# A change to a kernel

A Trainium2 kernel in raw Bass. Each change is traced through the code before it is run; then its result is given, and at the end why.

## The inputs

From the reference program:

~~~python
D_MODEL = 1024
BATCH = 1
SEQ = 2048
DEPTH = 1
POOL_WINDOWS = (2, 4, 8, 16)
POOL_GROUPS = 4
POOL_GROUP_DIM = D_MODEL // 8
POOL_WIDTH = POOL_GROUPS * POOL_GROUP_DIM
HEAD_DIM = 64
ATT_PATTERNS = ((128, 1), (512, 4), (2048, 16))
HEADS_PER_GROUP = 4
N_ATT_HEADS = HEADS_PER_GROUP * len(ATT_PATTERNS)
ATT_WIDTH = N_ATT_HEADS * HEAD_DIM
ATT_OUT_WIDTH = HEADS_PER_GROUP * HEAD_DIM
ALIBI_MAX_BIAS = 8.0
ATT_BLOCK = 128
IN_WIDTH = POOL_WIDTH + 3 * ATT_WIDTH + 2 * D_MODEL
N_EXPERT_GROUPS = 4
EXPERTS_PER_GROUP = 8
N_EXPERTS = N_EXPERT_GROUPS * EXPERTS_PER_GROUP
EXPERT_TOPK = 2
D_EXPERT = D_MODEL // 2
MOE_BLOCK = 128
RMS_EPS = 1e-6
kernel_name = 'hybrid_pool_dilated_attn_hmoe_block'
_drawn_inputs = setup_inputs
def setup_inputs(seed: int = 0) -> dict:
    key = jax.random.key(seed)
    ks = jax.random.split(key, 24)
    f32 = jnp.float32
    L, D = DEPTH, D_MODEL
    def nrm(k, shape, scale):
        return jax.random.normal(k, shape, f32) * scale
    return {
        'x': nrm(ks[0], (BATCH, SEQ, D), 1.0),
        'c': nrm(ks[1], (BATCH, D), 1.0),
        'w_ada': nrm(ks[2], (L, D, 6 * D), 0.5 * D ** -0.5),
        'b_ada': nrm(ks[3], (L, 6 * D), 0.02),
        'g_pre_mix': 1.0 + nrm(ks[4], (L, D), 0.02),
        'g_post_mix': 1.0 + nrm(ks[5], (L, D), 0.02),
        'g_pre_ffn': 1.0 + nrm(ks[6], (L, D), 0.02),
        'g_post_ffn': 1.0 + nrm(ks[7], (L, D), 0.02),
        'w_in': nrm(ks[8], (L, D, IN_WIDTH), D ** -0.5),
        'w_pool_group': nrm(ks[9], (L, POOL_GROUPS, POOL_GROUP_DIM, POOL_GROUP_DIM), POOL_GROUP_DIM ** -0.5),
        'pool_scale': 1.0 + nrm(ks[10], (L, POOL_WIDTH), 0.02),
        'w_branch_pool': nrm(ks[11], (L, POOL_WIDTH, D), POOL_WIDTH ** -0.5),
        'w_branch_att': nrm(ks[12], (L, ATT_OUT_WIDTH, D), ATT_OUT_WIDTH ** -0.5),
        'w_out': nrm(ks[13], (L, D, D), D ** -0.5),
        'w_group_router': nrm(ks[14], (L, D, N_EXPERT_GROUPS), D ** -0.5),
        'b_group_router': nrm(ks[15], (L, N_EXPERT_GROUPS), 0.01),
        'w_expert_router': nrm(ks[16], (L, D, N_EXPERTS), D ** -0.5),
        'b_expert_router': nrm(ks[17], (L, N_EXPERTS), 0.01),
        'w_exp_gate': nrm(ks[18], (L, N_EXPERTS, D, D_EXPERT), D ** -0.5),
        'w_exp_up': nrm(ks[19], (L, N_EXPERTS, D, D_EXPERT), D ** -0.5),
        'w_exp_down': nrm(ks[20], (L, N_EXPERTS, D_EXPERT, D), D_EXPERT ** -0.5),
    }
def setup_inputs(seed=0):
    import zlib
    import numpy as np
    out = dict(_drawn_inputs(seed))
    spreads = {}
    factors = {'g_post_ffn': 8.0, 'b_group_router': 4.119, 'b_expert_router': 3.374}
    for name, (base, spread) in spreads.items():
        noise = np.random.default_rng([zlib.crc32(name.encode()), seed]).standard_normal(out[name].shape)
        drawn = base * np.exp(spread * noise) if base else spread * noise
        out[name] = jnp.asarray(drawn.astype(out[name].dtype))
    for name, factor in factors.items():
        out[name] = (out[name] * factor).astype(out[name].dtype)
    return out
~~~

## The kernel

This version passes the check below. Parts that the changes do not touch are left out, as marked.

~~~python
from contextlib import ExitStack
import concourse.bass as bass
from concourse import mybir
P = 128
D = 1024
SEQ = 2048
KD = D // P
TILES = SEQ // P
TG = SEQ // 512
POOL_WINDOWS = (2, 4, 8, 16)
POOL_TILES = len(POOL_WINDOWS)
HEADS = 12
# ... lines 13 to 19 left out
DE = 512
KE = DE // P
NB = 64
SUM_TILES = 20
NR = EG + NE
ADA_PAIR, ROW_PAIR, CUT_PAIR, ZERO_PAIR, QK_PAIR = 2, 11, 12, 14, 15
KP_MIX = POOL_TILES + 2
EARLY_K = 5
CUT, CUT_RAW = 512, 4
# ... lines 29 to 35 left out
ds = bass.ds
class Chain:
    def __init__(self, eng, sem):
        self.eng, self.sem, self.at, self.n = eng, sem, 0, 0
    def link(self, ins):
        self.n += 1
        ins.then_inc(self.sem, 1)
        self.eng.wait_ge(self.sem, self.at + self.n)
    def turn(self, at):
        self.at, self.n = at, 0
class Scope:
# ... lines 47 to 49 left out
    def sb(self, name, shape, dt=F32):
        return self.ctx.enter_context(self.nc.sbuf_tensor(f"{self.name}_{name}", shape, dt))
    def ps(self, name, shape, dt=F32):
        return self.ctx.enter_context(self.nc.psum_tensor(f"{self.name}_{name}", shape, dt))
    def sem(self, name):
        self.sems.append(self.nc.alloc_semaphore(f"{self.name}_{name}"))
        return self.sems[-1]
# ... lines 57 to 59 left out
def project(nc, x, c, g_pre_mix, ident, w_in, w_ada, h_hi, h_lo, proj, b_ada, gains, mod_dram, y_sum, w_branch_pool, w_branch_att, w_out,
            branch_cut, out_cut, first_qk):
    COLS, RING, XBUF, G = 2 * D, 3, 8, 2
    GROUPS, QUARTERS, WIDE = TILES // G, 4, G * P
    FIRST_GATE = GATE_TILE // 2
    X_FIRST, HALF = 3, KD // 2
    assert IN_TILES // 2 - FIRST_GATE == KD
    with ExitStack() as ctx:
# ... lines 68 to 86 left out
        summed = [s.sem(f"summed{i}") for i in range(2)]
# ... lines 88 to 93 left out
        ada_rows, ada_cols = s.sb("rows", [3 * KD, P]), s.sb("cols", [P, 3 * KD])
        shift, scale = s.sb("shift", [P, KD]), s.sb("scale", [P, KD])
        eps = s.sb("eps", [P, 1])
        ms, root, rstd = s.sb("ms", [P, TILES]), s.sb("root", [P, TILES]), s.sb("rstd", [P, TILES])
        c_loaded, rows_loaded = s.sem("c_loaded"), s.sem("rows_loaded")
        chunk_loaded = [s.sem(f"chunk_loaded{r}") for r in range(RING)]
# ... lines 100 to 115 left out
        def chunk(k):
            r = k % RING
# ... lines 118 to 121 left out
        def x_landed(eng, t):
            eng.wait_ge(x_loaded[t % XBUF], 16 * (t // XBUF + 1))
# ... lines 124 to 129 left out
        def later_rows(n):
            t, cols = n * CUT // D, ds(n * CUT % D, CUT)
            if t < POOL_TILES:
                return w_branch_pool[0, ds(t * P, P), cols]
            return w_branch_att[0, ds((t - POOL_TILES) * P, P), cols] if t < KP_MIX else w_out[0, ds((t - KP_MIX) * P, P), cols]
        def later_cut(n, part):
            t, cols = n * CUT // D, ds(n * CUT % D, CUT)
            return branch_cut[part, ds(t * P, P), cols] if t < KP_MIX else out_cut[part, ds((t - KP_MIX) * P, P), cols]
# ... lines 138 to 141 left out
        with nc.Block() as block:
            @block.sync
            def _(sp):
# ... lines 145 to 158 left out
                for k in range(KD):
                    if k >= RING:
                        sp.wait_ge(chunk_used, k - RING + 1)
                    sp.dma_start(chunk(k), ada[:, k, 0:COLS]).then_inc(chunk_loaded[k % RING], 16)
# ... lines 163 to 171 left out
                for t in range(4, TILES):
# ... lines 173 to 181 left out
                for j in range(1, PAIRS):
# ... lines 183 to 205 left out
                    if j >= ZERO_PAIR:
                        for n in range(4 * (j - ZERO_PAIR), 4 * (j - ZERO_PAIR) + 4):
                            sp.dma_start(y_sum[ds(n * P, P), :], zero).then_inc(sum_zeroed, 16)
# ... lines 209 to 216 left out
            def _(act):
                def weight_high(j, u):
                    act.wait_ge(loaded[u], 16 * j + 16)
                    act.wait_ge(summed[u], TG * j + TG)
                    nc.scalar.activation(w_hi[:, u, :, :], raw[:, u, :, :], ACT.Copy).then_inc(hi_ready[u], 1)
                def mean_square(t):
# ... lines 223 to 225 left out
                    nc.scalar.activation(sq, x_tile(t), ACT.Square, accum_out=ms[:, t:t + 1]).then_inc(squared, 1)
# ... lines 227 to 269 left out
            def _(pe):
                for u in range(2):
                    pe.sem_inc(summed[u], TG)
# ... lines 273 to 278 left out
                def pair_of_tiles(j):
                    for u in range(2):
                        pe.wait_ge(lo_ready[u], j + 1)
                        for tg in range(TG):
                            pe.wait_ge(taken[u], TG * j + tg + 1)
                            for k in range(KD):
                                mm = three(u, tg, k)
                            mm.then_inc(summed[u], 1)
                def turn(step):
# ... lines 288 to 294 left out
                    for k in range(2):
                        for m in range(G):
                            tr = pe.transpose(turn_bank(step)[:, k, ds(m * P, P)], x_tile(G * g + m)[:, ds((2 * q + k) * P, P)],
                                              ident[:, :])
                    tr.then_inc(turned, 1)
                def first_pair(u, tg, first, last):
                    pe.wait_ge(lo_ready[u], 1)
                    pe.wait_ge(h_lo_ready, 2 * tg + 2)
                    for k in range(KD):
                        mm = three(u, tg, k)
                        for step in range(first + (last - first) * k // KD, first + (last - first) * (k + 1) // KD):
                            turn(step)
                    mm.then_inc(summed[u], 1)
                pe.wait_ge(rows_loaded, 32)
                pe.transpose(bias_cols, ada_rows[:, :], ident[0:3 * KD, 0:3 * KD]).then_inc(cols_turned, 1)
# ... lines 310 to 313 left out
                for half in range(2):
                    for m in range(2):
                        for i in range(HALF):
                            mm = pe.matmul(mod_cols(half, m)[:, i:i + 1], mod_acc[:, ds((KD * m + HALF * half + i) * P, P)], ones[:, :],
                                           start=True, stop=True)
                    mm.then_inc(mod_summed, 1)
# ... lines 320 to 344 left out
            def _(dve):
# ... lines 346 to 368 left out
                def add_chunk(k):
                    dve.wait_ge(chunk_loaded[k % RING], 16 * (k // RING + 1))
# ... lines 371 to 415 left out
                def take(j, u, dilation):
                    view = out[:, u, :].rearrange("p (r m) -> p m r", r=dilation)
                    per = 512 // dilation
                    for tg in range(TG):
                        dve.wait_ge(summed[u], TG * j + TG + tg + 1)
# ... lines 421 to 445 left out
                for j in range(first, PAIRS):
# ... lines 447 to 466 left out
                    if j == ROW_PAIR - 1:
                        dve.wait_ge(bias_loaded, 16)
                        for n in range(8):
                            cols = ds(n * 512, 512)
                            dve.wait_ge(row_summed, n + 1)
                            dve.tensor_tensor(mod_row[:, cols], psum[0:1, 0, n % TG, :], mod_row[:, cols], ALU.add).then_inc(row_added, 1)
                        dve.wait_ge(row_added, 8)
def constants(nc, ident):
    with ExitStack() as ctx:
        s = Scope(nc, ctx, "const")
        zeroed, ready = s.sem("zeroed"), s.sem("ready")
        with nc.Block() as block:
            @block.gpsimd
            def _(pool):
                pool.memset(ident[:, :], 0.0).then_inc(zeroed, 1)
                pool.wait_ge(zeroed, 1)
                pool.affine_select(out=ident[:, :], in_=ident[:, :], compare_op=ALU.not_equal, fill=1.0,
# ... lines 484 to 487 left out
def attend(nc, proj, ident, att, branch_cut, w_pool_group, pool_scale, wb_hi, wb_lo, wg, scale, pooled,
           w_group_router, w_expert_router, b_group_router, b_expert_router, wr, rbias, first_qk):
    units = []
    for g, dilation in enumerate(DILATIONS):
        blocks_of_residue = TILES // dilation
        width = P if blocks_of_residue == 1 else 2 * P
        step = 512 // width
        for pair in range(PAIRS_OF_GROUP):
            for b in range(0, TILES, step):
# ... lines 497 to 504 left out
    with ExitStack() as ctx:
        s = Scope(nc, ctx, "att")
        second_qk, v_raw = s.sb("second_qk", [P, 2, SEQ]), s.sb("v_raw", [P, 2, SEQ])
        v = s.sb("v", [P, 2, TILES, P])
# ... lines 509 to 517 left out
        p_turn = s.ps("p_turn", [P, 2, 512])
# ... lines 519 to 532 left out
        def copy_turn(eng, copy, turn, a, dst):
            eng.wait_ge(turned[a], turn + 1)
            copy(dst, p_turn[:, a, :]).then_inc(copied[a], 1)
        def v_dst(q, half, a):
            return v[:, q % 2, ds(8 * half + 4 * a, 4), :].rearrange("p b f -> p (b f)")
        def copy_v(eng, copy, n, a):
            q = pair_of[n]
            if n in v_half_at:
                if q >= 2:
                    eng.wait_ge(weighed, last_of[q - 2] + 1)
                copy_turn(eng, copy, turn_of[n] - 1, a, v_dst(q, v_half_at[n], a))
        def copy_probs(eng, copy, n, a):
            if n >= 2:
                eng.wait_ge(weighed, n - 1)
            copy_turn(eng, copy, turn_of[n], a, probs_dst(n, a))
        with nc.Block() as block:
            @block.sync
            def _(sp):
# ... lines 551 to 568 left out
                for n, (g, pair, b, step, width) in enumerate(units):
# ... lines 570 to 574 left out
                    per = TILES // dilation
# ... lines 576 to 586 left out
            def _(pool):
# ... lines 588 to 601 left out
                for q in range(6):
# ... lines 603 to 605 left out
                    for a in range(2):
                        head = HPG * g + 2 * pair + a
                        slope = 2.0 ** (-8.0 * (head + 1) / HEADS) * DILATIONS[g]
                        src = dist_own if DILATIONS[g] == TILES else dist
                        w = src.shape[1]
# ... lines 611 to 616 left out
            def _(pe):
                def scores(n):
# ... lines 619 to 624 left out
                    for m in range(step):
                        blk = b + m
                        before = max(blk - 1, 0) if width == 2 * P else blk
                        for a in range(2):
                            part = ds(64 * a, 64)
                            if width == 2 * P and blk == 0:
                                for half in range(2):
                                    mm = pe.matmul(p_score[:, n % 2, a, ds(half * P, P)], qk(q, 0)[part, 0:P],
                                                   qk(q, 1)[part, 0:P], start=True, stop=True)
                                continue
                            mm = pe.matmul(p_score[:, n % 2, a, ds(m * width, width)],
                                           qk(q, 0)[part, ds(blk * P, P)],
                                           qk(q, 1)[part, ds(before * P, width)], start=True, stop=True)
                    mm.then_inc(scored, 1)
                def turn(index, tile):
                    for a in range(2):
                        if index:
                            pe.wait_ge(copied[a], index)
                        for m in range(4):
                            tr = pe.transpose(p_turn[:, a, ds(m * P, P)], tile(a, m), ident[:, :])
# ... lines 645 to 653 left out
                def weigh(n):
# ... lines 655 to 661 left out
                    for a in range(2):
                        for m in range(step):
                            for half in range(halves):
                                blk = max(b + m + half + 1 - halves, 0)
                                mm = pe.matmul(p_out[:, n % 2, ds((m * 2 + a) * 64, 64)],
                                               probT[:, n % 2, a, ds((m * halves + half) * P, P)],
                                               v[:, q % 2, blk, ds(64 * a, 64)], start=(half == 0), stop=(half == halves - 1))
                    mm.then_inc(weighed, 1)
# ... lines 670 to 680 left out
            def _(act):
# ... lines 682 to 693 left out
                copy = lambda d, x: nc.scalar.activation(d, x, ACT.Copy)
                exps(0)
                copy_v(act, copy, 0, 0)
                exps(1)
                for n in range(N):
                    copy_probs(act, copy, n, 0)
                    if n + 1 < N:
                        copy_v(act, copy, n + 1, 0)
# ... lines 702 to 704 left out
            def _(dve):
                def soft(n):
# ... lines 707 to 714 left out
                    first = width == P or b % (TILES // DILATIONS[g]) == 0
# ... lines 716 to 747 left out
def out_tile(pe, bank, z_hi, z_lo, t, wo_hi, wo_lo, late_hi, late_lo, k, cols):
    m_hi, m_lo = merged_tile(z_hi, t)[:, k, :], merged_tile(z_lo, t)[:, k, :]
    w_hi, w_lo = (wo_hi[:, k, cols], wo_lo[:, k, cols]) if k < EARLY_K else (late_hi[:, k - EARLY_K, cols], late_lo[:, k - EARLY_K, cols])
    pe.matmul(bank, m_hi, w_hi, start=(k == 0), stop=False)
    pe.matmul(bank, m_hi, w_lo, start=False, stop=False)
    return pe.matmul(bank, m_lo, w_hi, start=False, stop=(k == KD - 1))
def merge(nc, proj, att, ident, w_hi, w_lo, wg, scale, pooled, z_hi, z_lo, out_cut, wo_hi, wo_lo, merged, y):
# ... lines 755 to 758 left out
    DUOS = TILES // 2
    RP, RA, BANKS = 14, 5, 4
    AHEAD = 2
    with ExitStack() as ctx:
# ... lines 763 to 779 left out
        late_loaded = [s.sem(f"late_loaded{k}") for k in range(EARLY_K, KD)]
# ... lines 781 to 787 left out
        p_turn = lambda n: n if n < KD else 2 * n - KD + 1
# ... lines 789 to 799 left out
        with nc.Block() as block:
# ... lines 801 to 860 left out
            def _(pool):
# ... lines 862 to 865 left out
                pool.wait_ge(y_summed, p_turn(UNITS - 1) + 1)
                for k in range(EARLY_K, KD):
                    for i, w in enumerate((w_hi, w_lo)):
                        pool.dma_start(w[:, k - EARLY_K, :], out_cut[i, ds(k * P, P), :]).then_inc(late_loaded[k - EARLY_K], 16)
            @block.tensor
            def _(pe):
# ... lines 872 to 879 left out
                def turn(p):
# ... lines 881 to 883 left out
                    for k in range(KA):
                        for i in range(2):
                            tr = pe.transpose(y[:, 1, ds((p % 2) * 512 + (2 * k + i) * P, P)], o[:, p % 2, i, ds(k * P, P)], ident[:, :])
                    tr.then_inc(o_turned, 1)
                def branch(n, index, k0, k1, in_hi, in_lo):
                    c, d = divmod(n, KD)
                    if index >= BANKS:
                        pe.wait_ge(y_taken, index - BANKS + 1)
                    cols, bank = ds(d * P, P), y_bank(index)
                    for k in range(k0, k1):
                        x_hi, x_lo = in_hi[:, c % 2, k - k0, :], in_lo[:, c % 2, k - k0, :]
                        pe.matmul(bank, w_hi[:, k, cols], x_hi, start=(k == k0), stop=False)
                        pe.matmul(bank, w_hi[:, k, cols], x_lo, start=False, stop=False)
                        mm = pe.matmul(bank, w_lo[:, k, cols], x_hi, start=False, stop=(k == k1 - 1))
                    mm.then_inc(y_summed, 1)
                mix_pooled(0, range(KP))
                for n, phase, d in steps_of_stage():
# ... lines 901 to 904 left out
                    if phase < CHUNKS:
                        if d == 0:
                            pe.wait_ge(z_lo_ready, KP * (phase + 1))
                        branch(n + KD, p_turn(n + KD), 0, KP, z_hi, z_lo)
# ... lines 909 to 916 left out
                for ks in (range(EARLY_K), range(EARLY_K, KD)):
                    for t in range(AHEAD):
                        for half in range(2):
                            cols = ds(half * 512, 512)
                            for k in ks:
                                if k >= EARLY_K:
                                    pe.wait_ge(late_loaded[k - EARLY_K], 32)
                                out_tile(pe, y[:, t, cols], z_hi, z_lo, t, wo_hi, wo_lo, w_hi, w_lo, k, cols)
# ... lines 925 to 966 left out
            def _(dve):
# ... lines 968 to 1002 left out
                def apply_p(n):
                    gate = gate_p[:, n % RP, :]
                    dve.wait_ge(p_gated, n + 1)
                    dve.wait_ge(y_summed, p_turn(n) + 1)
                    dve.tensor_tensor(gate, y_bank(p_turn(n)), gate, ALU.mult).then_inc(y_taken, 1)
# ... lines 1008 to 1033 left out
LAST = TILES - 1
# ... lines 1035 to 1061 left out
    chain.link(dve.tensor_tensor(c["both"][:, tiles, :], pick[:, 0, tiles, :], pick[:, 1, tiles, :], ALU.add))
    for t in range(first, end):
        chain.link(dve.tensor_tensor(c["prefix"][:, t + 1, :], c["prefix"][:, t, :], c["both"][:, t, :], ALU.add))
def mix_out(nc, x, merged, pooled, z_hi, z_lo, wo_hi, wo_lo, late_hi, late_lo, y, mod_dram, ident, wr, rbias, x1_dram, h_dram, logits,
            choice):
    with ExitStack() as ctx:
# ... lines 1068 to 1089 left out
        with nc.Block() as block:
            @block.sync
            def _(sp):
# ... lines 1093 to 1106 left out
                for t in range(2, TILES):
                    if t + 2 < TILES:
# ... lines 1109 to 1111 left out
            def _(act):
# ... lines 1113 to 1118 left out
                def squares(src, wait, col, squared, rooted, count):
                    act.wait_ge(*wait)
                    if count >= 3:
                        act.wait_ge(recips, 2 * (count - 2))
                    nc.scalar.activation(sq[:, :], src, ACT.Square, accum_out=ms[:, col:col + 1]).then_inc(squared, 1)
                    act.wait_ge(squared, count)
                    nc.scalar.activation(root[:, col:col + 1], ms[:, col:col + 1], ACT.Sqrt, scale=1.0 / D,
                                         bias=eps[:, 0:1]).then_inc(rooted, 1)
                split(2)
                split(3)
                for t in range(TILES + 1):
                    if t >= 1:
# ... lines 1131 to 1133 left out
                        squares(x1[:, u % 3, :], (x1_ready, t), 2 + u % 2, x_squared, x_rooted, t)
                        act.dma_start(x1_dram[ds(u * P, P), :], x1[:, u % 3, :]).then_inc(x1_stored[u % 3], 16)
                    if t < TILES:
                        squares(y[:, t % 2, :], (y_half, 2 * t + 2), t % 2, y_squared, y_rooted, t + 1)
                    if t + 4 < TILES:
# ... lines 1139 to 1143 left out
                for i in range(3):
                    act.wait_ge(x1_stored[i], 16 * len(range(i, TILES, 3)))
                for i in range(2):
                    act.wait_ge(h_stored[i], 16 * TILES // 2)
            @block.gpsimd
            def _(pool):
# ... lines 1150 to 1159 left out
                for t in range(LAST + 1):
# ... lines 1161 to 1167 left out
                    if t + 4 < TILES:
                        low(t + 4)
            @block.tensor
            def _(pe):
                def product(t, half):
                    bank = y[:, t % 2, ds(half * 512, 512)]
                    cols = ds(half * 512, 512)
# ... lines 1175 to 1177 left out
                    for k in range(KD):
                        mm = out_tile(pe, bank, z_hi, z_lo, t, wo_hi, wo_lo, late_hi, late_lo, k, cols)
                    mm.then_inc(y_half, 1)
                def turn(t):
# ... lines 1182 to 1184 left out
                    for k in range(KD):
                        tr = pe.transpose(turned_h[:, ds(k * P, P)], h[:, t % 2, ds(k * P, P)], ident[:, :])
                    tr.then_inc(h_turned, 1)
                def route(t):
# ... lines 1189 to 1191 left out
                    for k in range(KD):
                        mm = pe.matmul(p_logit[:, t % 2, 0:NR], hT[:, k, :], wr[:, k, :], start=(k == 0), stop=(k == KD - 1))
                    mm.then_inc(logit_summed, 1)
                pe.sem_inc(y_half, 4)
                for t in range(1, TILES + 1):
                    if t < TILES - 1:
                        product(t + 1, 0)
                    turn(t - 1)
                    if t < TILES - 1:
# ... lines 1201 to 1203 left out
            def _(dve):
# ... lines 1205 to 1233 left out
                for t in range(TILES):
# ... lines 1235 to 1254 left out
def load_part(eng, g, e, raw_gu, raw_d, w_gate, w_up, w_down, loaded):
    if g < GU:
        half, kp = divmod(g, 4)
        for m, w in enumerate((w_gate, w_up)):
            eng.dma_start(raw_gu[:, g, m, :, :], w[0, ds(e, 1), ds(kp * 2 * P, 2 * P), ds(half * H2, H2)]
                          .rearrange("e (k p) f -> p (e k) f", p=P)).then_inc(loaded, 16)
    else:
        eng.dma_start(raw_d[:, g - GU, :], w_down[0, ds(e, 1), ds((g - GU) * P, P), :].rearrange("e p f -> p (e f)")
                      ).then_inc(loaded, 16)
H2 = DE // 2
GU, PARTS = 8, 12
def x1_part(t, raw_gu, raw_d):
    return raw_gu[:, t, :, :, :].rearrange("p m k f -> p (m k f)") if t < GU else raw_d[:, t - GU, :]
def route(nc, logits, choice, ident, table, slot_rows, slot_place, slot_share, raw_gu, raw_d, w_gate, w_up, w_down):
    L, T2 = TILES, 2
    with ExitStack() as ctx:
# ... lines 1271 to 1280 left out
        gmax, top, pick, both, prefix = (choice[n] for n in ("gmax", "top", "pick", "both", "prefix"))
# ... lines 1282 to 1289 left out
        index, index2 = s.sb("index", [P, T2 * L], I32), s.sb("index2", [P, T2 * L], I32)
# ... lines 1291 to 1301 left out
        with nc.Block() as block:
# ... lines 1303 to 1323 left out
            def _(pe):
# ... lines 1325 to 1330 left out
                for n in range(T2 * L):
# ... lines 1332 to 1335 left out
                    mm = pe.matmul(p_rows[:, 0:2 * NB], is_low[:, n, :], value[:, n, :], start=(n == 0), stop=(n == T2 * L - 1))
                mm.then_inc(rows_summed, 1)
                pe.wait_ge(entries_ready, 1)
                for r in range(3):
                    mm = pe.matmul(p_table[0:1, ds(r * (NB + 1), NB + 1)], entries[:, r:r + 1], ident[0:NB + 1, 0:NB + 1],
                                   start=True, stop=True)
                mm.then_inc(table_turned, 1)
            @block.sync
            def _(sp):
                for g in range(PARTS):
                    load_part(sp, g, 0, raw_gu, raw_d, w_gate, w_up, w_down, first_loaded)
                sp.wait_ge(first_loaded, 16 * (2 * GU + KE))
# ... lines 1348 to 1360 left out
            def _(dve):
                chain = Chain(dve, steps)
                tt = dve.tensor_tensor
                choose(dve, chain, logits, choice, TILES - BATCH, TILES)
# ... lines 1365 to 1396 left out
                chain.link(dve.tensor_scalar(index[:, :], flat, P - 1, None, ALU.bitwise_and))
                dve.tensor_copy(slot_low[:, :], index[:, :]).then_inc(index_ready, 1)
# ... lines 1399 to 1409 left out
                dve.scalar_tensor_tensor(out=cmp[:, 1, :], in0=begin[every, :], scalar=row_of[every, 0:1], in1=some[every, :],
                                         op0=ALU.is_equal, op1=ALU.mult)
                chain.link(dve.scalar_tensor_tensor(out=cmp[:, 2, :], in0=begin[every, :], scalar=row_of[every, 0:1],
                                                    in1=some[every, :], op0=ALU.is_le, op1=ALU.mult))
                chain.link(dve.tensor_reduce(entries[:, :], cmp[:, :, :], AX.X, ALU.add))
                dve.tensor_scalar(entries[:, 2:3], entries[:, 2:3], -1.0, None, ALU.add).then_inc(entries_ready, 1)
                dve.wait_ge(rows_summed, 1)
                dve.tensor_scalar(slot_rows[:, 0:NB], p_rows[:, 0:NB], -1.0, 0.0, ALU.add, ALU.max).then_inc(rows_ready, 1)
                dve.tensor_copy(slot_share[:, :], p_rows[:, ds(NB, NB)]).then_inc(rows_ready, 1)
                dve.tensor_copy(found[:, :], p_rows[:, 0:NB]).then_inc(rows_ready, 1)
                chain.link(dve.tensor_scalar(place[:, :], p_rows[:, 0:NB], 0.0, dummy[:, 0:1], ALU.is_equal, ALU.mult))
                dve.wait_ge(rows_ready, 3)
                dve.scalar_tensor_tensor(out=slot_place[:, :], in0=place[:, :], scalar=-1.0, in1=found[:, :],
                                         op0=ALU.add, op1=ALU.add).then_inc(rows_ready, 1)
                dve.wait_ge(table_turned, 1)
                chain.link(dve.tensor_copy(table[:, 0:3, :].rearrange("o r b -> o (r b)"), p_table[0:1, 0:3 * (NB + 1)]))
                dve.memset(table[:, 1, 0:1], 0).then_inc(table_ready, 1)
                dve.tensor_copy(table[:, 3, 0:1], now[0:1, NE - 1:NE]).then_inc(table_ready, 1)
                dve.wait_ge(rows_ready, 4)
# ... lines 1429 to 1439 stand in the diff
        act_g = s.sb("act_g", [P, 2, H2])
# ... lines 1441 to 1447 stand in the diff
        p_gu = s.ps("p_gu", [P, 2, 2, 512])
        p_y = s.ps("p_y", [P, 2, 512])
        part_loaded = [s.sem(f"part_loaded{g}") for g in range(PARTS)]
        hi_ready = [s.sem(f"hi_ready{g}") for g in range(PARTS)]
        lo_ready = [s.sem(f"lo_ready{g}") for g in range(PARTS)]
        used = [s.sem(f"used{g}") for g in range(PARTS)]
        turned = [s.sem(f"turned{i}") for i in range(2)]
        hi_taken = [s.sem(f"hi_taken{i}") for i in range(2)]
        lo_taken = [s.sem(f"lo_taken{i}") for i in range(2)]
        silu_ready = [s.sem(f"silu_ready{i}") for i in range(2)]
        hid_ready = [s.sem(f"hid_ready{i}") for i in range(2)]
        row_ready, row_seen, gathered, place_ready, first_ready, turn_seen, added, scattered, y_ready, x1_loaded = (s.sem(n) for n in (
# ... lines 1460 to 1473 stand in the diff
            count = entry(eng, 3, 0, NB)
            with eng.Fori(0, NB) as b:
                with eng.If(b < count):
                    body(b)
            return count
        def raw_part(g):
            return raw_gu[:, g, :, :, :] if g < GU else raw_d[:, g - GU, :]
        def hi_part(g):
            return hi_gu[:, g, :, :, :] if g < GU else hi_d[:, g - GU, :]
        def lo_part(g):
            return lo_gu[:, g, :, :, :] if g < GU else lo_d[:, g - GU, :]
        def cut_high(act, g, n, b):
            act.wait_ge(part_loaded[g], (32 if g < GU else 16) * n)
            if b is not None:
                act.wait_ge(used[g], b + 1)
            nc.scalar.activation(hi_part(g), raw_part(g), ACT.Copy).then_inc(hi_ready[g], 1)
        def cut_low(dve, g, n, b):
            dve.wait_ge(hi_ready[g], n)
            if b is not None:
                dve.wait_ge(used[g], b + 1)
            dve.tensor_tensor(lo_part(g), raw_part(g), hi_part(g), ALU.subtract).then_inc(lo_ready[g], 1)
        with nc.Block() as block:
            @block.sync
            def _(sp):
                def load(e, before):
                    for g in range(PARTS):
                        sp.wait_ge(lo_ready[g], before)
                        load_part(sp, g, e, raw_gu, raw_d, w_gate, w_up, w_down, part_loaded[g])
                for g in range(PARTS):
                    sp.sem_inc(part_loaded[g], 32 if g < GU else 16)
                def reload(b):
                    with sp.If(entry(sp, 1, b, 1) > 0):
# ... lines 1506 to 1530 stand in the diff
                    pool.wait_ge(turned[1], 2 * b + 3)
                    pool.tensor_copy(row[:, :], slot_rows[:, ds(b, 1)]).then_inc(row_ready, 1)
                    pool.wait_ge(row_ready, b + 1)
                    pool.sem_inc(row_seen, 1)
                    pool.indirect_dma_start(out=xg[:, :], out_offset=None, in_=h_dram,
                                            in_offset=bass.IndirectOffsetOnAxis(ap=row[:, 0:1], axis=0)).then_inc(gathered, 16)
                def add_to_sum(rows):
                    pool.indirect_dma_start(out=y_sum, out_offset=bass.IndirectOffsetOnAxis(ap=rows[:, 0:1], axis=0),
                                            in_=ys[:, :], in_offset=None, compute_op=ALU.add).then_inc(added, 16)
                def scatter(b):
                    pool.wait_ge(added, 16 * b + 16)
                    pool.sem_inc(scattered, 1)
                    pool.tensor_copy(place[:, :], slot_place[:, ds(b, 1)]).then_inc(place_ready, 1)
                    pool.wait_ge(place_ready, b + 1)
                    pool.wait_ge(y_ready, b + 2)
                    pool.sem_inc(turn_seen, 1)
                    add_to_sum(place)
                def block_of(b):
                    gather(b + 2)
                    scatter(b)
                pool.memset(eps[:, :], EPS).then_inc(eps_ready, 1)
                pool.memset(ys[:, :], 0.0).then_inc(first_ready, 1)
# ... lines 1553 to 1559 left out
            def _(pe):
                pe.sem_inc(turned[1], 4)
                def turn(half, tiles, src, count):
                    pe.wait_ge(lo_taken[half], count)
                    for m in range(tiles):
                        tr = pe.transpose(p_turn[:, half, ds(m * P, P)], src(m), ident[:, :])
# ... lines 1566 to 1573 left out
                def block_of(b):
                    n = entry(pe, 2, b, NE) + 1
                    def gate_up(half, kp):
                        g = 4 * half + kp
                        pe.wait_ge(lo_ready[g], n)
                        for k in range(2):
                            for m in range(2):
                                mm = three(p_gu[:, half, m, 0:H2], xT_hi[:, 2 * kp + k, :], xT_lo[:, 2 * kp + k, :],
                                           hi_gu[:, g, m, k, :], lo_gu[:, g, m, k, :], kp + k == 0, kp == 3 and k == 1)
                        mm.then_inc(used[g], 1)
                    def down(k):
                        pe.wait_ge(lo_ready[GU + k], n)
                        for half in range(2):
                            cols = ds(half * 512, 512)
                            mm = three(p_y[:, half, :], hT_hi[:, k, :], hT_lo[:, k, :], hi_d[:, k, cols], lo_d[:, k, cols],
                                       k == 0, k == KE - 1)
                        mm.then_inc(used[GU + k], 1)
# ... lines 1591 to 1595 left out
                    for kp in range(4):
                        if kp == 2:
                            pe.wait_ge(lo_taken[1], 2 * b + 2)
                        gate_up(0, kp)
                    pe.wait_ge(hid_ready[1], b + 1)
                    gate_up(1, 0)
                    gate_up(1, 1)
                    turn_h(0)
                    gate_up(1, 2)
                    gate_up(1, 3)
                    turn_x(0, b + 1)
                    pe.wait_ge(lo_taken[0], 2 * b + 3)
                    pe.wait_ge(y_ready, b + 1)
                    down(0)
                    turn_h(1)
                    down(1)
                    turn_x(1, b + 1)
                    pe.wait_ge(lo_taken[1], 2 * b + 3)
                    down(2)
                    down(3)
# ... lines 1616 to 1621 stand in the diff
                def take_high(half, dst, n_tiles, count):
                    act.wait_ge(turned[half], count + (4 if half else 0))
                    copy(dst, p_turn[:, half, 0:n_tiles * P]).then_inc(hi_taken[half], 1)
                def take_x(half, b):
                    take_high(half, xT_hi[:, ds(4 * half, 4), :].rearrange("p k c -> p (k c)"), 4, 2 * b + 1)
                def block_of(b):
                    new = entry(act, 1, b + 1, 1)
                    n = entry(act, 2, b + 1, NE) + 1
                    def cuts(parts):
                        with act.If(new > 0):
                            for g in parts:
                                cut_high(act, g, n, b)
                    def silu(half):
                        act.wait_ge(used[4 * half + 3], b + 1)
                        nc.scalar.activation(act_g[:, half, :], p_gu[:, half, 0, 0:H2], ACT.Silu).then_inc(silu_ready[half], 1)
                    def take_h(half):
                        take_high(half, hT_hi[:, ds(2 * half, 2), :].rearrange("p k c -> p (k c)"), 2, 2 * b + 2)
                    silu(0)
                    cuts(range(0, 2))
                    take_h(0)
                    cuts(range(2, 3))
                    silu(1)
                    take_x(0, b + 1)
                    take_h(1)
                    cuts(range(3, 4))
                    take_x(1, b + 1)
                    cuts(range(4, PARTS))
                    act.wait_ge(used[PARTS - 1], b + 1)
                    act.wait_ge(scattered, b + 1)
                    nc.scalar.activation(ys[:, :], p_y[:, :, :].rearrange("p a c -> p (a c)"), ACT.Copy,
                                         scale=slot_share[:, ds(b, 1)]).then_inc(y_ready, 1)
                for g in range(PARTS):
                    cut_high(act, g, 1, None)
                    if g == 1:
                        take_x(0, 0)
                        take_x(1, 0)
                by_blocks(act, block_of)
# ... lines 1659 to 1673 stand in the diff
                for u in range(2):
                    dve.sem_inc(hid_ready[u], 1)
                    dve.sem_inc(lo_taken[u], 1)
                def take_low(half, dst, hi, n_tiles, count):
                    dve.wait_ge(hi_taken[half], count)
                    dve.tensor_tensor(dst, p_turn[:, half, 0:n_tiles * P], hi, ALU.subtract).then_inc(lo_taken[half], 1)
                def flat(t, k, n):
                    return t[:, ds(k, n), :].rearrange("p k c -> p (k c)")
                def take_x(half, b):
                    take_low(half, flat(xT_lo, 4 * half, 4), flat(xT_hi, 4 * half, 4), 4, 2 * b + 1)
                def block_of(b):
                    new = entry(dve, 1, b + 1, 1)
                    n = entry(dve, 2, b + 1, NE) + 1
                    def cuts(parts):
                        with dve.If(new > 0):
                            for g in parts:
                                cut_low(dve, g, n, b)
                    def multiply(half):
                        dve.wait_ge(silu_ready[half], b + 1)
                        dve.wait_ge(used[4 * half + 3], b + 1)
                        dve.tensor_tensor(hid[:, half, :], p_gu[:, half, 1, 0:H2], act_g[:, half, :], ALU.mult
                                          ).then_inc(hid_ready[half], 1)
                    def take_h(half):
                        take_low(half, flat(hT_lo, 2 * half, 2), flat(hT_hi, 2 * half, 2), 2, 2 * b + 2)
                    multiply(0)
                    cuts(range(0, 2))
                    take_h(0)
                    cuts(range(2, 3))
                    multiply(1)
                    take_x(0, b + 1)
                    take_h(1)
                    cuts(range(3, 4))
                    take_x(1, b + 1)
                    cuts(range(4, PARTS))
                for g in range(PARTS):
                    cut_low(dve, g, 1, None)
                    if g == 1:
                        take_x(0, 0)
                        take_x(1, 0)
# ... lines 1713 to 1730 stand in the diff
    def dram(name, shape, dt=F32):
        return nc.dram_tensor(name, shape, dt).ap()
    mod_dram = dram("modulation", (1, 4 * D))
    proj = dram("projected", (IN_TILES * P, SEQ))
    att = dram("attended", (len(DILATIONS), SEQ, HPG * ROW))
    merged = dram("merged", (D, SEQ))
    x1_dram = dram("x_mixed", (SEQ, D))
    h_dram = dram("h_moe", (SEQ, D))
    y_sum = dram("y_sum", (SUM_TILES * P, D))
    branch_cut = dram("branch_cut", (2, KP_MIX * P, D))
    out_cut = dram("out_cut", (2, D, D))
    with ExitStack() as ctx:
        def top(name, shape, dt=F32, side="left"):
            return ctx.enter_context(nc.sbuf_tensor(name, shape, dt, side=side))
        ident = top("ident", [P, P])
        constants(nc, ident)
        ahead = ExitStack()
        first_qk = ahead.enter_context(nc.sbuf_tensor("first_qk", [P, 2, SEQ], F32, side="right"))
        with ExitStack() as mixer:
            h_hi = mixer.enter_context(nc.sbuf_tensor("h_hi", [P, KD, SEQ], F32R))
            h_lo = mixer.enter_context(nc.sbuf_tensor("h_lo", [P, KD, SEQ], F32R))
            project(nc, x, c, g_pre_mix, ident, w_in, w_ada, h_hi, h_lo, proj, b_ada, (g_post_mix, g_pre_ffn, g_post_ffn), mod_dram, y_sum, w_branch_pool,
# ... lines 1753 to 1755 left out
        logits = top("logits", [P, TILES, NR])
        with ExitStack() as mixed:
            def mid(name, shape, dt=F32):
                return mixed.enter_context(nc.sbuf_tensor(name, shape, dt))
# ... lines 1760 to 1763 left out
            attend(nc, proj, ident, att, branch_cut, w_pool_group, pool_scale, wb_hi, wb_lo, wg, scale, pooled,
                   w_group_router, w_expert_router, b_group_router, b_expert_router, wr, rbias, first_qk)
            ahead.close()
            with ExitStack() as late:
                def right(name, shape):
                    return late.enter_context(nc.sbuf_tensor(name, shape, F32R, side="right"))
                y = late.enter_context(nc.psum_tensor("y", [P, 2, D], F32))
                wo_hi, wo_lo = right("wo_hi", [P, EARLY_K, D]), right("wo_lo", [P, EARLY_K, D])
                z_hi, z_lo = right("z_hi", [P, 2, POOL_TILES, 512]), right("z_lo", [P, 2, POOL_TILES, 512])
                merge(nc, proj, att, ident, wb_hi, wb_lo, wg, scale, pooled, z_hi, z_lo, out_cut, wo_hi, wo_lo, merged, y)
                choice = {n: mid(f"choice_{n}", shape)[tuple(slice(None) for _ in shape)] for n, shape in (
                    ("iota_e", [P, NE]), ("gmax", [P, TILES]), ("gtmp", [P, TILES, EG]), ("sel", [P, TILES]), ("el", [P, BATCH, NE]),
                    ("etmp", [P, BATCH, NE]), ("top", [P, 2, TILES]), ("pick", [P, 2, TILES, NE]), ("both", [P, TILES, NE]),
                    ("prefix", [P, TILES + 1, NE]))}
                mix_out(nc, x, merged, pooled, z_hi, z_lo, wo_hi, wo_lo, wb_hi, wb_lo, y, mod_dram, ident, wr, rbias, x1_dram, h_dram,
                        logits, choice)
            raw_gu, raw_d = top("raw_gu", [P, GU, 2, 2, H2], side="right"), top("raw_d", [P, KE, D], side="right")
            route(nc, logits, choice, ident, table, slot_rows, slot_place, slot_share, raw_gu, raw_d, w_exp_gate, w_exp_up, w_exp_down)
        experts(nc, table, slot_rows, slot_place, slot_share, ident, h_dram, raw_gu, raw_d, w_exp_gate, w_exp_up, w_exp_down,
                y_sum, x1_dram, mod_dram[0:1, ds(3 * D, D)], out)
# ... lines 1784 to 1786 left out
def kernel(**inputs):
# ... lines 1788 to 1792 left out
    for name in _INS:
        a = np.ascontiguousarray(inputs[name])
        arrays[f"in_{name}"] = a
        args[name] = nc.dram_tensor(f"in_{name}", a.shape, mybir.dt.from_np(a.dtype), kind="ExternalInput").ap()
# ... lines 1797 to 1800 left out
~~~

## The check

Each version is built for the chip and then run in the instruction-level simulator with its race detector on. The run must end, and the outputs must be finite and agree with the reference within bounds. A version can fail by a data race, a semaphore race, a deadlock, NaN or inf, wrong values, a read of memory that it has not written, or a refusal by the build. The simulator fills memory that was never written with NaN and refuses most reads of bytes that still belong to an earlier tile. The race detector takes semaphore waits and drains, with what follows from them, as order. Queue order serves between TensorE's matmuls and transposes, except in the row-tile case below; on another engine it does not order a compute instruction's write after an earlier compute instruction's read, whatever the distance. It also counts as data races, when nothing orders them, two engines on one PSUM bank and 32-partition quadrant, reads included; two matmuls from different row tiles of one tiling mode into one bank and quadrant; and two Pool instructions in which different Q7 cores both read or both write the same 16 partitions, the cores being counted from each operand's start partition. A wait on an engine's compute instruction covers its earlier compute instructions. Most reads of SBUF or PSUM bytes last written under another tensor's name are refused, padding included.

## Change 1, to the kernel above

~~~diff
--- before.py
+++ after.py
@@ -1429,11 +1429,15 @@
                 dve.wait_ge(table_ready, 2)
 def experts(nc, table, slot_rows, slot_place, slot_share, ident, h_dram, raw_gu, raw_d, w_gate, w_up, w_down, y_sum, x1_dram,
             gate_dram, out):
-    RING = 8
+    BY_PE = range(1, TILES - 1, 2)
+    BY_DVE = [t for t in range(TILES) if t not in BY_PE]
     with ExitStack() as ctx:
         s = Scope(nc, ctx, "moe")
-        hi_gu, lo_gu = s.sb("hi_gu", [P, GU, 2, 2, H2], F32R), s.sb("lo_gu", [P, GU, 2, 2, H2], F32R)
-        hi_d, lo_d = s.sb("hi_d", [P, KE, D], F32R), s.sb("lo_d", [P, KE, D], F32R)
+        with ExitStack() as weights:
+            lo_gu, hi_d, lo_d = (weights.enter_context(nc.sbuf_tensor(f"moe_{n}", shape, F32R)) for n, shape in (
+                ("lo_gu", [P, GU, 2, 2, H2]), ("hi_d", [P, KE, D]), ("lo_d", [P, KE, D])))
+        y_all = s.sb("y_all", [P, TILES, D])
+        hi_gu = s.sb("hi_gu", [P, GU, 2, 2, H2], F32R)
         row, place, spare = s.sb("row", [P, 1], I32), s.sb("place", [P, 1], I32), s.sb("spare", [P, 1], I32)
         xg = s.sb("xg", [P, D])
         xT_hi, xT_lo = s.sb("xT_hi", [P, KD, P], F32R), s.sb("xT_lo", [P, KD, P], F32R)
@@ -1441,7 +1445,7 @@
         hid = s.sb("hid", [P, 2, H2])
         hT_hi, hT_lo = s.sb("hT_hi", [P, KE, P], F32R), s.sb("hT_lo", [P, KE, P], F32R)
         ys = s.sb("ys", [P, D])
-        y_more = s.sb("y_more", [P, RING - 1, D])
+        x1_late = s.sb("x1_late", [P, TILES - PARTS, D])
         mod, eps = s.sb("mod", [P, D]), s.sb("eps", [P, 1])
         ms, root, rstd = s.sb("ms", [P, TILES]), s.sb("root", [P, TILES]), s.sb("rstd", [P, TILES])
         p_turn = s.ps("p_turn", [P, 2, 512])
@@ -1460,14 +1464,14 @@
             "row_ready", "row_seen", "gathered", "place_ready", "first_ready", "turn_seen", "added", "scattered", "y_ready", "x1_loaded"))
         mod_loaded, eps_ready, warmed, squared, rooted, recips, scaled, summed = (s.sem(n) for n in (
             "mod_loaded", "eps_ready", "warmed", "squared", "rooted", "recips", "scaled", "summed"))
-        y_loaded = [s.sem(f"y_loaded{i}") for i in range(RING)]
-        y_stored = [s.sem(f"y_stored{i}") for i in range(RING)]
-        late_loaded = [s.sem(f"late_loaded{t}") for t in range(PARTS, TILES)]
+        y_loaded = [s.sem(f"y_loaded{t}") for t in range(TILES)]
+        y_stored, evicted, pe_added = s.sem("y_stored"), s.sem("evicted"), s.sem("pe_added")
         def y_tile(t):
-            i = t % RING
-            return y_more[:, i - 1, :] if i else ys[:, :]
-        def y_landed(eng, t):
-            eng.wait_ge(y_loaded[t % RING], 16 * (t // RING + 1))
+            return y_all[:, t, :]
+        def x1_tile(t):
+            return x1_part(t, raw_gu, raw_d) if t < PARTS else x1_late[:, t - PARTS, :]
+        def sum_bank(j):
+            return (p_gu[:, 0, :, :], p_gu[:, 1, :, :], p_y[:, :, :])[j % 3]
         def entry(eng, r, b, top):
             return eng.value_load(table[0:1, r, ds(b, 1)], min_val=0, max_val=top)
         def by_blocks(eng, body):
@@ -1506,25 +1510,22 @@
                         load(entry(sp, 0, b, NE - 1), entry(sp, 2, b, NE))
                 sp.dma_start(mod[:, :], gate_dram.partition_broadcast(P)).then_inc(mod_loaded, 16)
                 count = by_blocks(sp, reload)
+                sp.dma_start(x1_late[:, :, :], x1_dram[PARTS * P:TILES * P, :].rearrange("(t p) d -> p t d", p=P)).then_inc(x1_loaded, 16)
                 cut = entry(sp, 2, NB, NE) + 1
                 for g in range(PARTS):
                     sp.wait_ge(lo_ready[g], cut)
                     sp.dma_start(x1_part(g, raw_gu, raw_d), x1_dram[ds(g * P, P), :]).then_inc(x1_loaded, 16)
-                def load_y(t):
-                    sp.dma_start(y_tile(t), y_sum[ds(t * P, P), :]).then_inc(y_loaded[t % RING], 16)
                 sp.wait_ge(added, 16 * count + 16)
-                for t in range(RING):
-                    load_y(t)
                 for t in range(TILES):
-                    sp.wait_ge(summed, t + 1)
-                    sp.dma_start(out[0, ds(t * P, P), :], y_tile(t)).then_inc(y_stored[t % RING], 16)
-                    if t < TILES - PARTS:
-                        sp.dma_start(x1_part(t, raw_gu, raw_d), x1_dram[ds((PARTS + t) * P, P), :]).then_inc(late_loaded[t], 16)
-                    if 1 <= t and t - 1 + RING < TILES:
-                        sp.wait_ge(y_stored[(t - 1) % RING], 16 * ((t - 1) // RING + 1))
-                        load_y(t - 1 + RING)
-                for i in range(RING):
-                    sp.wait_ge(y_stored[i], 16 * len(range(i, TILES, RING)))
+                    sp.dma_start(y_tile(t), y_sum[ds(t * P, P), :]).then_inc(y_loaded[t], 16)
+                late = [t + 1 if t in BY_PE else t - 1 if t - 1 in BY_PE else t for t in range(TILES)]
+                for t in late:
+                    if t in BY_PE:
+                        sp.wait_ge(evicted, BY_PE.index(t) + 1)
+                    else:
+                        sp.wait_ge(summed, BY_DVE.index(t) + 1)
+                    sp.dma_start(out[0, ds(t * P, P), :], y_tile(t)).then_inc(y_stored, 16)
+                sp.wait_ge(y_stored, 16 * TILES)
             @block.gpsimd
             def _(pool):
                 def gather(b):
@@ -1616,6 +1617,26 @@
                 for half in range(2):
                     turn_x(half, 0)
                 by_blocks(pe, block_of)
+                def x1_in(j):
+                    for half in range(2):
+                        cols = ds(half * 512, 512)
+                        pe.matmul(sum_bank(j)[:, half, :], ident[:, :], x1_tile(BY_PE[j])[:, cols], start=True, stop=False)
+                def y_in(j):
+                    t = BY_PE[j]
+                    pe.wait_ge(scaled, t + 1)
+                    for half in range(2):
+                        cols = ds(half * 512, 512)
+                        mm = pe.matmul(sum_bank(j)[:, half, :], ident[:, :], y_tile(t)[:, cols], start=False, stop=True)
+                    mm.then_inc(pe_added, 1)
+                pe.wait_ge(warmed, 1)
+                pe.wait_ge(x1_loaded, 16 * PARTS + 16)
+                for j in range(len(BY_PE) + 2):
+                    if j < len(BY_PE):
+                        if j >= 3:
+                            pe.wait_ge(evicted, j - 2)
+                        x1_in(j)
+                    if j >= 2:
+                        y_in(j - 2)
             @block.scalar
             def _(act):
                 copy = lambda dst, src: nc.scalar.activation(dst, src, ACT.Copy)
@@ -1659,15 +1680,26 @@
                 act.wait_ge(eps_ready, 1)
                 nc.scalar.activation(root[:, 0:1], eps[:, :], ACT.Sqrt).then_inc(warmed, 1)
                 act.wait_ge(warmed, 1)
-                for t in range(TILES):
-                    y_landed(act, t)
+                def squares(t):
+                    act.wait_ge(y_loaded[t], 16)
                     if t >= 2:
                         act.wait_ge(squared, t - 1)
-                    nc.scalar.activation(p_gu[:, t % 2, :, :].rearrange("p m c -> p (m c)"), y_tile(t), ACT.Square,
+                    nc.scalar.activation(p_turn[:, :, :].rearrange("p a c -> p (a c)"), y_tile(t), ACT.Square,
                                          accum_out=ms[:, t:t + 1]).then_inc(squared, 1)
                     act.wait_ge(squared, t + 1)
                     nc.scalar.activation(root[:, t:t + 1], ms[:, t:t + 1], ACT.Sqrt, scale=1.0 / D,
                                          bias=eps[:, 0:1]).then_inc(rooted, 1)
+                def evict(t):
+                    j = BY_PE.index(t)
+                    act.wait_ge(pe_added, j + 1)
+                    copy(y_tile(t), sum_bank(j).rearrange("p a c -> p (a c)")).then_inc(evicted, 1)
+                for t in range(TILES):
+                    squares(t)
+                    if t - 4 in BY_PE:
+                        evict(t - 4)
+                for t in range(TILES - 4, TILES):
+                    if t in BY_PE:
+                        evict(t)
             @block.vector
             def _(dve):
                 dve.sem_inc(y_ready, 1)
@@ -1713,18 +1745,17 @@
                 by_blocks(dve, block_of)
                 def add(t):
                     dve.wait_ge(scaled, t + 1)
-                    if t >= PARTS:
-                        dve.wait_ge(late_loaded[t - PARTS], 16)
-                    dve.tensor_tensor(y_tile(t), y_tile(t), x1_part(t % PARTS, raw_gu, raw_d), ALU.add).then_inc(summed, 1)
+                    dve.tensor_tensor(y_tile(t), y_tile(t), x1_tile(t), ALU.add).then_inc(summed, 1)
                 dve.wait_ge(mod_loaded, 16)
-                dve.wait_ge(x1_loaded, 16 * PARTS)
+                dve.wait_ge(x1_loaded, 16 * PARTS + 16)
                 for t in range(TILES):
                     dve.wait_ge(rooted, t + 1)
                     dve.reciprocal(rstd[:, t:t + 1], root[:, t:t + 1]).then_inc(recips, 1)
                     dve.wait_ge(recips, t + 1)
                     dve.scalar_tensor_tensor(out=y_tile(t), in0=y_tile(t), scalar=rstd[:, t:t + 1],
                                              in1=mod[:, :], op0=ALU.mult, op1=ALU.mult).then_inc(scaled, 1)
-                    add(t)
+                    if t in BY_DVE:
+                        add(t)
 def build(nc, x, c, w_ada, b_ada, g_pre_mix, g_post_mix, g_pre_ffn, g_post_ffn, w_in, w_pool_group, pool_scale,
           w_branch_pool, w_branch_att, w_out, w_group_router, b_group_router, w_expert_router, b_expert_router,
           w_exp_gate, w_exp_up, w_exp_down, out):
~~~

### Trace

1. The diff, hunk by hunk.
 - Names: `RING` goes; `BY_PE` = 1,3,…,13 (7 tiles) and `BY_DVE` the other 9.
 - SBUF: `lo_gu`, `hi_d`, `lo_d` are allocated in an inner stack that closes at once; `y_all` follows, then `hi_gu`. `x1_late` replaces `y_more`.
 - Semaphores: 16 `y_loaded`, one `y_stored`, `evicted`, `pe_added`; `late_loaded` goes. `x1_tile` and `sum_bank` are new.
 - SP: loads `x1_late`, loads all y tiles, stores in the order `late`.
 - PE: `x1_in`, `y_in` into `p_gu` and `p_y`.
 - ACT: the Square's output moves from `p_gu` to `p_turn`; `evict` copies sums back.
 - DVE: `add` only for `BY_DVE`; `x1_loaded` waits for 16 more.

2. Space and overlay. `lo_gu` is 8·2·2·256·4 = 32 KiB, `hi_d` and `lo_d` 16 KiB each: 64 KiB. `y_all` is 16·1024·4 = 64 KiB, so it lies on exactly these three, and `hi_gu` comes after. Weights plus `y_all` total 96 KiB, as the weights did before; `x1_late` is 16 KiB against 28 KiB for `y_more`. The total shrinks. Semaphores: 8+8+4 = 20 become 16+3 = 19.

3. Do y loads overwrite weights still in use? SP first runs `sp.wait_ge(lo_ready[g], cut)` for all 12 parts, so every `cut_low` write is over, and the `hi_d` writes behind `hi_ready` with it. It then waits `added` ≥ 16·count+16. The last scatter waits `y_ready` ≥ b+2, posted by the ACT copy into `ys`, which waits `used[PARTS - 1]` ≥ b+1, posted by `down(3)`. A wait on that matmul covers earlier PE reads of `lo_gu`, `hi_d`, `lo_d`. Each `y_all` tile is then written under its own name by DMA before ACT reads it behind `y_loaded[t]` ≥ 16. Closed.

4. `x1_loaded`: one DMA for `x1_late` and 12 for the raw parts give 13·16 = 208 = `16 * PARTS + 16`. Both waits ask for the full total, so completion order does not matter. `x1_dram` rows 1536 to 2047 reshape to [128, 4, 1024], matching `x1_late`. Closed.

5. PE operands. `ident`, `x1_tile` and `y_tile` are F32; the moving slice is 512 columns and each output is one 2 KiB bank. `x1_in` starts a bank's group and `y_in` closes it; each half has its own bank, so no `start` clears another open group. First trips: j=0 writes `p_gu[:, 0]`, j=1 `p_gu[:, 1]`, j=2 `p_y`, then `y_in(0)`. At j=3 `evicted` ≥ 1 guards reuse of `p_gu[:, 0]`. Last: j=6 waits `evicted` ≥ 4, and j=8 runs `y_in(6)` for tile 13. The first writes follow `warmed`, posted by ACT after its `ys` copy read `p_y`; DVE's `p_gu` reads end before `hid_ready`, which leads through the PE's hidden turn and `down` to `used[PARTS - 1]`. Closed.

6. Deadlock? `squares(t)` needs only the load. `evict(1)` comes at t=5 and needs `pe_added` 1, which needs `scaled` ≥ 2, hence `rooted` ≥ 2: already issued. `evict(11)` comes at t=15, `evict(13)` in the tail. SP's order is 0,2,1,4,3,…,14,13,15; `summed` and `evicted` are each waited in increasing order, and `y_stored` only at 256. It runs out.

7. `evict` overwrites `y_tile(t)`: DVE's scaling precedes `y_in` through `scaled`, PE's read precedes through `pe_added`, and ACT's own Square read was waited on with `act.wait_ge(squared, t + 1)`. Closed.

8. The Square's new target: `p_turn[:, :, :]`, both halves, hence two banks on all partitions. Who touched these last? PE's `turn_x(half, b + 1)`, ACT's `take_x` and DVE's `take_x`, which reads `p_turn[:, half, 0:n_tiles * P]` in `take_low`. This runs in the last block too, for b+1 = count. Is DVE's final read ordered before `squares(0)`?
 DVE's order is `take_x(0, b + 1)`, `take_h(1)`, `cuts(range(3, 4))`, `take_x(1, b + 1)`, `cuts(range(4, PARTS))`.
 `lo_taken[1]` starts at 1 and is 2 after `take_x(1, 0)`; in block b `take_h(1)` makes it 2b+3 and `take_x(1, b + 1)` makes it 2b+4.
 PE's waits before `down(2)` ask for 2b+3, so they cover `take_h(1)` and, before it, `take_x(0, b + 1)`. Half 0 is ordered. The value 2b+4 is asked for only in the following block, `pe.wait_ge(lo_taken[1], 2 * b + 2)` with b one higher, which does not run after the last.

9. Other paths from DVE's `take_x(1, count)` to ACT. The cuts after it run only if `new > 0`; in `route` row 1 counts experts whose `begin` equals the block and that have rows (`some`), and no such expert begins at block count, so no `lo_ready` increment follows. SP's `cut` is thus met by cuts before this read. `added` leads back to ACT's own `ys` copy and to PE's `down(3)`, neither of which waits for 2b+4. `eps_ready` is posted near the kernel part's start and `warmed` by ACT. `squares(0)` waits only `y_loaded[0]`. DVE's next increments (`recips`, `scaled`) come after `rooted`, too late. A few Pool lines are left out; the printed `gather` and `scatter` wait only on PE, DMA, ACT, Pool itself and, in `y_ready`, DVE's opening `sem_inc`.

10. So ACT's Square into `p_turn[:, 1, :]` and DVE's last `take_low` read of that bank have no order between them. The Trainium skill's PSUM page says ScalarE writing and VectorE reading one bank and quadrant at once collide. The former target `p_gu` had its DVE reads ordered through `hid_ready`. In time the DMA round trip probably separates the two accesses, but the detector counts only waits and drains, with what follows from them.

11. Weighing: overlay, counts, banks and progress hold. The one fault is the unordered ACT write against DVE's last read of `p_turn` half 1, present on every schedule since no wait exists. The forecast is a data race at `squares(0)`; some doubt remains from the unseen Pool lines.

Verdict before the run: it fails with a data race (chance of passing: 14 in 100).

### Result

The version failed with a data race.

~~~text
PsumBankConflict: PSUM bank conflict (core 0): Activation WRITE(moe_p_turn) and the earlier DVE READ(moe_p_turn) both use PSUM bank 1, partitions 0-31, and nothing orders them: the earlier instruction is DVE instruction #1714 and engine Activation is only synchronized with DVE instructions through #1713.
Prior Instruction I-10125 : DVE TensorTensor wait:S[moe_hi_taken1]>=R[DVE_tmp_10109] out=[dt.float32r@moe_xT_lo_set+512:[[1024, 128], [1, 512]]] in=[dt.float32@moe_p_turn_set+512:[[1024, 128], [1, 512]], dt.float32r@moe_xT_hi_set+512:[[1024, 128], [1, 512]]] op=AluOpType.subtract  update:S[moe_lo_taken1]++1
Current Instruction I-9900 : ACT Activation wait:S[moe_y_loaded0]>=16 out=[dt.float32@moe_p_turn_set:[[1024, 128], [1, 1024]], dt.float32@moe_ms_set:[[16, 128], [1, 1]]] in=[dt.float32@moe_y_all_set:[[16384, 128], [1, 1024]], 0, 1, 0] func=ActivationFunctionType.Square  update:S[moe_squared]++1
~~~

## Trying a fix

Steps 8 to 10 found this fault: I-9900 is `squares(0)`, writing `moe_p_turn` behind `moe_y_loaded0` alone; I-10125 is DVE's last `take_x(1, b + 1)`, reading bank 1. ACT must wait for that read's `lo_taken[1]` increment, whose final value is 2·count+2.

~~~diff
--- before.py
+++ after.py
@@ -1677,5 +1677,6 @@
                         take_x(0, 0)
                         take_x(1, 0)
-                by_blocks(act, block_of)
+                count = by_blocks(act, block_of)
+                act.wait_ge(lo_taken[1], 2 * count + 2)
                 act.wait_ge(eps_ready, 1)
                 nc.scalar.activation(root[:, 0:1], eps[:, :], ACT.Sqrt).then_inc(warmed, 1)
~~~

`lo_taken[1]` starts at 1, reaches 2 in `take_x(1, 0)` and gains 2 per block, so only DVE's last read brings it to 2·count+2, and no increment follows. The wait also covers half 0. DVE needs only ACT and PE work already issued, so no deadlock arises. `count` serves after the loop as it does in SP. The remaining risk is a second fault in the new tail, hidden because the first conflict ended the run. Chance of passing: 87 in 100.

The patched version passed the check.

The run confirms that waiting for 2·count+2 orders DVE's last read before the Square, and that the tail hid no second fault from the check; the patched version was not run on a chip. This cures the fault and keeps the whole change. Placed right after `by_blocks`, the wait also orders the Sqrt, and through `warmed` the PE's `x1_in`, after that read, though neither touches `p_turn`.

## Why change 1 failed

The rule comes from the Trainium skill's PSUM page and from the check: two engines that use one bank and quadrant need an order between them, and a wait supplies it only if it covers the last access: it must ask, directly or through another engine, for what that access or a later compute instruction of its engine posts, or for an increment behind a wait or drain that covers the access. Before the change the Square wrote `p_gu`, whose DVE reads come before `take_h(1)`; PE waits for that with 2b+3 before `down(2)`, and ACT waits for `down(3)`. A chip would report a bank collision if the accesses met; the y loads in between make that unlikely (not run).

The trace in hindsight. Steps 8 to 10 decided it: they named the buffer, the half, the DVE read and the missing wait for 2b+4. The failing run settles the doubt left in steps 9 and 11 about the unseen Pool lines: no path through Pool ordered the read. The patched version keeps the overlay, the PE sums, the counts and the store order that steps 2 to 7 closed, so the simulator accepts them; this settles nothing about a chip.

To carry over. When scratch output moves to another PSUM tensor, find each engine's last access to that tensor, the final loop trip included, and the semaphore value it posts, then check that some wait on the new writer's path, its own or one that leads to it through other engines, asks for that value or for what a later compute instruction of that engine posts (a later `sem_inc` serves only behind a wait or drain that covers the access).
